# A change to a kernel

A Trainium2 kernel in raw Bass. Each change is traced through the code before it is run; then its result is given, and at the end why.

## The inputs

From the reference program:

~~~python
D_MODEL = 1024
BATCH = 1
SEQ = 256
DEPTH = 1
HEAD_DIM = 64
NSA_HEADS = 8
NSA_KV_GROUPS = 2
NSA_HPG = NSA_HEADS // NSA_KV_GROUPS
NSA_WIDTH = NSA_HEADS * HEAD_DIM
NSA_KV_COLS = NSA_KV_GROUPS * HEAD_DIM
FOX_HEADS = 8
FOX_WIDTH = FOX_HEADS * HEAD_DIM
CMP_BLOCK = 32
CMP_STRIDE = 16
CMP_HIDDEN = 256
SEL_BLOCK = 64
SEL_TOPN = 16
SEL_Q_BLOCK = 32
WINDOW = 512
Q_BLOCK = 128
N_EXPERTS = 32
TOP_K = 4
D_FF = D_MODEL
SWIGLU_LIMIT = 7.0
SWIGLU_ALPHA = 1.702
RMS_EPS = 1e-6
NEG_INF = -1e30
FORCED_SCORE = 1e9
S1 = NSA_WIDTH
S2 = S1 + 6 * NSA_KV_COLS
S3 = S2 + 3 * NSA_HEADS
S4 = S3 + 3 * FOX_WIDTH
S5 = S4 + FOX_HEADS
D_IN = S5 + 2 * D_MODEL
kernel_name = 'hybrid_nsa_fox_moe_block'
~~~

The reference program's inputs, by name, type and shape:

~~~text
x: float32 [1, 256, 1024]
g_attn: float32 [1, 1024]
w_in: float32 [1, 1024, 4896]
qn_nsa: float32 [1, 64]
kn_cmp: float32 [1, 64]
kn_sel: float32 [1, 64]
kn_win: float32 [1, 64]
pos_cmp_k: float32 [1, 32, 64]
w_ck1: float32 [1, 2048, 256]
b_ck1: float32 [1, 256]
w_ck2: float32 [1, 256, 64]
b_ck2: float32 [1, 64]
pos_cmp_v: float32 [1, 32, 64]
w_cv1: float32 [1, 2048, 256]
b_cv1: float32 [1, 256]
w_cv2: float32 [1, 256, 64]
b_cv2: float32 [1, 64]
b_nsa_gate: float32 [1, 24]
qn_fox: float32 [1, 64]
kn_fox: float32 [1, 64]
b_forget: float32 [1, 8]
w_up_nsa: float32 [1, 512, 1024]
w_up_fox: float32 [1, 512, 1024]
b_merge: float32 [1, 2048]
w_out: float32 [1, 1024, 1024]
g_mlp: float32 [1, 1024]
w_router: float32 [1, 1024, 32]
b_router: float32 [1, 32]
w_e_gate: float32 [1, 32, 1024, 1024]
b_e_gate: float32 [1, 32, 1024]
w_e_up: float32 [1, 32, 1024, 1024]
b_e_up: float32 [1, 32, 1024]
w_e_down: float32 [1, 32, 1024, 1024]
b_e_down: float32 [1, 32, 1024]
~~~

## The kernel

This version passes the check below. Parts that the changes do not touch are left out, as marked.

~~~python
import itertools
from contextlib import ExitStack
import concourse.bass as bass
from concourse import mybir
ALU = mybir.AluOpType
ACT = mybir.ActivationFunctionType
F32 = mybir.dt.float32
F32R = mybir.dt.float32r
I32 = mybir.dt.int32
AX = mybir.AxisListType
P = 128
T = 256
NT = T // P
D = 1024
KD = D // P
DH = 64
DE = DH + 1
HN = 8
G = 2
HF = 8
NC = 16
# ... lines 22 to 30 left out
RING = (3, 4, 5)
EX_ORDER = (7, 3, 6, 4, 5, 0, 1, 2)
EX_SLOTS = len(EX_ORDER)
IN_HEADS = EX_SLOTS
STEPS = 4
SLOPES = [2.0 ** (-8.0 * (h + 1) / HN) for h in range(HN)]
C_Q, C_KV = 0, 512
C_KW, C_GATE = 1024, 1280
C_FQ, C_FK, C_FV, C_FL, C_MERGE = 1304, 1816, 2328, 2840, 2848
R_GA, R_GM, R_PK, R_PV, R_BK1, R_BV1, R_BM = 0, 8, 16, 32, 48, 50, 52
R_QN, R_KC, R_KS, R_KW, R_QF, R_KF, R_ALL = 68, 69, 70, 71, 72, 73, 74
B_GATE, B_CK2, B_CV2, B_ROUTER, B_ALL = 0, 32, 96, 160, 192
def build(nc, a, out):
    with ExitStack() as ctx:
        def sb(name, shape, dt=F32):
            return ctx.enter_context(nc.sbuf_tensor(name, shape, dt))
        def sem(name):
            return ctx.enter_context(nc.semaphore(name))
        banks = [ctx.enter_context(nc.psum_tensor(f"bank{i}", [P, 512], F32)) for i in range(4)]
        bank45 = ctx.enter_context(nc.psum_tensor("bank45", [P, 2, 512], F32))
        bank67 = ctx.enter_context(nc.psum_tensor("bank67", [P, 2, 512], F32))
        PJ = [banks[0], banks[1]]
        S = [banks[2], banks[3]]
        TB = [bank45[:, 0, :], bank45[:, 1, :]]
        OB = [bank67[:, 0, :], bank67[:, 1, :]]
# ... lines 56 to 58 left out
        PROJ = [bank67[:, 0, :], bank67[:, 1, :], banks[2], banks[3]] + [banks[0], banks[1]] * 4
        LIFT = [banks[0], banks[1], banks[2], banks[3], bank67[:, 0, :], bank67[:, 1, :], banks[0], banks[1]]
        FIRST_BANKS = [banks[2], banks[0], bank67[:, 0, :], bank45[:, 0, :]]
        LOGITS = [banks[0], banks[2]]
        LAST_TURN = [TB[0], banks[2]]
        with ExitStack() as parts:
# ... lines 65 to 70 stand in the diff
            oT_hi = parts.enter_context(nc.sbuf_tensor("oT_hi", [P, 4, 2, T], F32R))
        xn = sb("xn", [P, NT, D])
# ... lines 73 to 75 left out
        with ExitStack() as parts:
            parts.enter_context(nc.sbuf_tensor("expert_rows", [P, 1536], F32))
            bias_parts = parts.enter_context(nc.sbuf_tensor("bias_parts", [P, 2, 512], F32R))
        OT_PLACE = (0, 3, 1, 2)
        heads = sb("heads", [P, 7200])
        hT = heads[:, 4096:6144].rearrange("p (k t) -> p k t", t=T)
        e_bias = heads[:, 2048:3072].rearrange("p (m n) -> p m n", m=2)
        late = ring[:, 6, :]
        work = sb("work", [P, 2304])
        vrow = rows[0:R_ALL, 3712:3712 + P]
# ... lines 86 to 89 left out
        ident = sb("ident", [P, P])
        causal = sb("causal", [P, T])
        upto = sb("upto", [P, P])
        before = upto
        ones = sb("ones", [P, P])
# ... lines 95 to 111 left out
        q_tok = rows[:, o:o + NT * HN * DH].rearrange("p (t i u d) -> p t i u d", t=NT, u=G, d=DH); o += NT * HN * DH
# ... lines 113 to 118 left out
        vs = xflat[:, 0:256].rearrange("p (t g d) -> p t g d", t=NT, g=G)
        vw = xflat[:, 256:512].rearrange("p (t g d) -> p t g d", t=NT, g=G)
        fv = xflat[:, 512:1536].rearrange("p (t h d) -> p t h d", t=NT, h=HF)
        kc_dup = xflat[:, 1536:2048].rearrange("p (t g u d) -> p t g u d", t=NT, g=G, u=2)
        vc_dup = late[:, 2048:2560].rearrange("p (t g u d) -> p t g u d", t=NT, g=G, u=2)
# ... lines 124 to 142 left out
        sq = [work[:, 512 * i:512 * i + 512] for i in range(2)]
# ... lines 144 to 148 left out
        def sm_(n, shape=None, **kw):
            v = small[:, cur[0]:cur[0] + n]
            cur[0] += n
            assert cur[0] <= 760
            return v.rearrange(shape, **kw) if shape else v
        ss = sm_(2); rr = sm_(2); minus_half = sm_(8)
        ssq = sm_(8); rrq = sm_(8)
        gates = sm_(64, "p (t n) -> p t n", t=NT)
# ... lines 157 to 162 left out
        lg = sm_(64, "p (t e) -> p t e", t=NT); top8 = sm_(16, "p (t e) -> p t e", t=NT)
        above = sm_(64, "p (t e) -> p t e", t=NT)
        tot = sm_(8)
# ... lines 166 to 171 stand in the diff
        ck64 = late[0:NC, 3456:3456 + G * DH]
        ck_sq = late[0:NC, 3600:3728]
# ... lines 174 to 176 left out
        brow = late[0:1, 1856:1856 + B_ALL]
# ... lines 178 to 189 left out
        combT = work[0:E, 1152:1408].rearrange("p (t q) -> p t q", t=NT)
        logits = work[:, 1472:1536].rearrange("p (t e) -> p t e", t=NT)
# ... lines 192 to 198 stand in the diff
        second_in, quarter_done = [sem(f"second_half_in{i}") for i in range(3)], sem("first_quarter_done")
        vrow_set, pool_step, consts_made = map(sem, ("vrow_set", "pool_step", "consts_made"))
        mean_made, inv_made = sem("mean_made"), sem("inv_made")
# ... lines 202 to 208 stand in the diff
        proj_done, proj_read_a, proj_read_v = sem("proj_done"), sem("proj_read_a"), sem("proj_read_v")
        gates_kept, gates_tanh, f_abs, f_exp, f_ln, f_neg = map(sem, (
            "gates_kept", "gates_tanh", "f_abs", "f_exp", "f_ln", "f_neg"))
        f_summed, f_placed = sem("f_summed"), sem("f_placed")
        kv_turned, blk_made, hid_done, hid_in, hid_tanh, hid_made, hid_rows, hid_turned = map(sem, (
            "kv_turned", "blk_made", "hid_done", "hid_in", "hid_tanh", "hid_made", "hid_rows", "hid_turned"))
        ck_done, ck_kept, ck_turned, ck_ready = map(sem, ("ck_done", "ck_kept", "ck_turned", "ck_ready"))
        turned, kept_a, kept_v = sem("turned"), sem("kept_a"), sem("kept_v")
        cs_done, cs_max, cs_exp, cp_made, cp_turned, cpT_made = map(sem, (
            "cs_done", "cs_max", "cs_exp", "cp_made", "cp_turned", "cpT_made"))
        s_done, s_max, p_made, p_scaled, p_turned, pT_made, o_done = map(sem, (
            "s_done", "s_max", "p_made", "p_scaled", "p_turned", "pT_made", "o_done"))
        merge_done, merge_made = sem("merge_done"), sem("merge_made")
        oT_hi_made, oT_lo_made, up_done, y_made, yT_hi_made, yT_lo_made, out_used, out_done = map(sem, (
# ... lines 223 to 244 left out
        WIDE = [([q_tok[:, t, i] for t in range(NT)], qT[:, i, :], scaled[:, 16 + i:17 + i]) for i in range(4)] \
            + [([k[:, t] for t in range(NT)], kT, gain_of(row)) for k, kT, row in ((ks_tok, ksT, R_KS), (kw_tok, kwT, R_KW))]
        N_WIDE = len(WIDE)
        UNITS = [(fk_tok, fkT, 2 * i, gain_of(R_KF)) for i in range(4)] \
# ... lines 249 to 252 left out
        INVERTED = [rr[:, 0:1], rr[:, 1:2]] + [rrq[:, 0:G]] * 4 + [rrq] * 5 + [ck_r[0:NC, :], rrq] \
            + [rr[:, 0:1], rr[:, 1:2]]
        N_INV = len(INVERTED)
        CHAIN = 2
        block = ctx.enter_context(nc.Block())
        w_in = a["w_in"][0].rearrange("(k p) n -> p k n", p=P)
# ... lines 259 to 277 left out
        slot_of = {name: RING[i % len(RING)] for i, name in enumerate(in_ring)}
        slot_of["cv1"] = IN_HEADS
        view, arrives, n_in = {}, {}, [0] * (EX_SLOTS + 1)
# ... lines 281 to 293 left out
        def low_of(j):
            if j in LOW_BY_VECTOR:
                return (lo_made_v, LOW_BY_VECTOR.index(j) + 1)
            return (lo_made, LOW_BY_GPSIMD.index(j) + 1)
# ... lines 298 to 332 left out
        def wait_block(eng, name):
            s, v = arrives[name]
            eng.wait_ge(ring_in[s], v)
# ... lines 336 to 347 left out
        ex_src = {"gate": "w_e_gate", "up": "w_e_up", "down": "w_e_down"}
        def col(ap, n):
# ... lines 350 to 365 stand in the diff
            for r0, nr, name in ((R_GM, 8, "g_mlp"), (R_BK1, 2, "b_ck1"), (R_BV1, 2, "b_cv1"), (R_BM, 16, "b_merge")):
                sp.dma_start(vrow[r0:r0 + nr, :], a[name][0].rearrange("(r n) -> r n", r=nr)).then_inc(vec_in, 16)
            for r0, name in ((R_QN, "qn_nsa"), (R_KC, "kn_cmp"), (R_KS, "kn_sel"), (R_KW, "kn_win"),
                             (R_QF, "qn_fox"), (R_KF, "kn_fox")):
                n = G if r0 in (R_QN, R_KC, R_KS, R_KW) else 1
                sp.dma_start(vrow[r0:r0 + 1, 0:n * DH].rearrange("r (u d) -> r u d", u=n),
                             a[name].unsqueeze(1).to_broadcast([1, n, DH])).then_inc(vec_in, 16)
            for r0, name in ((R_PK, "pos_cmp_k"), (R_PV, "pos_cmp_v")):
                sp.dma_start(vrow[r0:r0 + 16, :], a[name][0].rearrange("(r u) d -> r (u d)", u=2)).then_inc(vec_in, 16)
            load("kw", BLOCKS[1][1])
            load("q", BLOCKS[2][1])
            def load_late():
                sp.dma_start(w_c2[:, 0, :, :], a["w_ck2"][0].rearrange("(c p) n -> p c n", p=P)).then_inc(w_c2_in, 16)
                sp.dma_start(w_c2[:, 1, :, :], a["w_cv2"][0].rearrange("(c p) n -> p c n", p=P)).then_inc(w_c2_in, 16)
                sp.dma_start(w_r[:, :, :], a["w_router"][0].rearrange("(k p) n -> p k n", p=P)).then_inc(w_r_in, 16)
# ... lines 381 to 392 left out
            def load_quarters(h):
                s = EX_ORDER[ex_place("down", h, STEPS - 1) % EX_SLOTS]
                for i in range(2):
                    part = slice(2048 * i, 2048 * i + 2048)
                    sp.dma_start(ring[:, s, part], source("down", h, E - 1)[:, part]).then_inc((ring_in[s], last_in[h])[i], 16)
# ... lines 398 to 404 left out
            def load_as_used(m, h, e, place):
# ... lines 406 to 409 left out
                load_part(m, h, e, place, 0)
                sp.wait_ge(*user)
# ... lines 412 to 417 stand in the diff
                    sp.wait_ge(vrow_set, 1)
                    for user in ex_freed[ex_place(m, h, 0, True)]:
# ... lines 420 to 498 left out
            for c in range(2):
                for t in range(NT):
# ... lines 501 to 505 left out
                    dst = out[0, P * t:P * t + P, :].rearrange("p (h c n) -> p h c n", h=2, c=2)
# ... lines 507 to 509 left out
        def _(pool):
# ... lines 511 to 543 left out
            def invert():
                r = INVERTED[turn[0]]
# ... lines 546 to 553 stand in the diff
                                    compare_op=ALU.not_equal, fill=1.0, base=0,
                                    pattern=[[0, HN], [-1, NC]], channel_multiplier=1)
# ... lines 556 to 560 left out
            nc.gpsimd.memset(blk[0], 0.0)
            nc.gpsimd.memset(blk[1], 0.0)
# ... lines 563 to 569 stand in the diff
            for t in range(NT):
                invert()
            pool.wait_ge(last_added, 1)
            for i, (c, t, h) in enumerate(POOL_ADDS):
                o = 512 * h + 256 * c
                pool.wait_ge(spread_copied, i + 1)
                nc.gpsimd.tensor_tensor(x[:, t, o:o + 256], x[:, t, o:o + 256], by_pool[i], ALU.add).then_inc(pool_added, 1)
        @block.scalar
        def _(act):
            n = [0]
            def step(ins):
                n[0] += 1
                ins.then_inc(a_step, 1)
# ... lines 583 to 591 stand in the diff
                    wait_block(act, name)
                for w, (k, n) in parts:
                    last = nc.scalar.activation(w_hi[:, k, n], w, ACT.Copy)
                last.then_inc(hi_made, 1)
# ... lines 596 to 616 stand in the diff
                act.wait_ge(turned, n + 1)
                if n < N_WIDE:
                    _, dst, gain = WIDE[n]
                    ins = nc.scalar.activation(dst, TB[0][:, 0:T], ACT.Copy, scale=gain)
                else:
                    _, dst, h0, gain = UNITS[n - N_WIDE]
                    ins = nc.scalar.activation(dst[:, h0:h0 + 2, :], TB[0][0:DE, :].rearrange("p (h t) -> p h t", h=2), ACT.Copy,
                                               scale=gain[0:DE, :])
                ins.then_inc(kept_a, 1)
            def next_high(b):
                for k in range(KD):
                    if k < KD - 1:
                        act.wait_ge(chunk_used, (KD - 1) * b + k + 1)
                    else:
# ... lines 631 to 638 stand in the diff
                    act.wait_ge(cs_max, 1)
                    nc.scalar.activation(cp, cp, ACT.Exp).then_inc(cs_exp, 1)
                act.wait_ge(proj_done, i + 1)
                if i == 11:
                    keep_high(MERGE)
                    keep_unit_a(8)
                dve_before = i if i < 10 else 10
# ... lines 646 to 662 stand in the diff
                        nc.scalar.activation(fa[:, :, :], gates[:, :, 24:32], ACT.Abs).then_inc(f_abs, 1)
                        act.wait_ge(f_abs, 1)
                        nc.scalar.activation(fb[:, :, :], fa[:, :, :], ACT.Exp, scale=-1.0).then_inc(f_exp, 1)
# ... lines 666 to 679 stand in the diff
                                     bias=scaled[:, c:c + 1]).then_inc(merge_made, 1)
            keep_high(MERGE + 1)
# ... lines 682 to 690 left out
            def keep_high_o(mix):
                act.wait_ge(o_done, mix + 1)
                for j in range(2):
                    nc.scalar.activation(oT_hi[:, OT_PLACE[2 * mix + j]], OB[j].rearrange("p (k t) -> p k t", k=2),
                                         ACT.Copy).then_inc(oT_hi_made, 1)
# ... lines 696 to 760 left out
            for c in range(2):
                act.wait_ge(last_down, c + 1)
                nc.scalar.activation(e_y[:, 256 * c:256 * c + 256], LAST_DOWN[c][:, 256 * c:256 * c + 256], ACT.Copy).then_inc(y_kept, 1)
            for i, (c, t, h) in enumerate(POOL_ADDS):
                act.wait_ge(last_spread, 2 * NT * c + 2 * t + h + 1)
                nc.scalar.activation(by_pool[i], LAST_BANKS[c][t][h][:, 256 * c:256 * c + 256], ACT.Copy).then_inc(spread_copied, 1)
        @block.vector
        def _(dve):
# ... lines 769 to 772 left out
                dve.wait_ge(v_step, n[0])
            n_inv = [0]
# ... lines 775 to 793 stand in the diff
            keep_hT_tile(R_GA, [PJ[0], PJ[1], S[0], S[1]], 0, 0)
            def keep_low_tile(t, js=(0, 1)):
                q = slice(P * t, P * t + P)
                for j in js:
# ... lines 798 to 815 stand in the diff
            def head_mean(i, n_heads):
                dve.wait_ge(proj_read_a, i + 1)
                step(nc.vector.tensor_reduce(ssq[:, 0:n_heads], sq[i % 2][:, 0:n_heads * DH].rearrange("p (h d) -> p h d", d=DH),
                                             AX.X, ALU.add))
                nc.vector.tensor_scalar(rrq[:, 0:n_heads], ssq[:, 0:n_heads], 1.0 / DH, EPS, ALU.mult, ALU.add).then_inc(mean_made, 1)
# ... lines 821 to 836 stand in the diff
                dve.wait_ge(kv_turned, v + 1)
                tb = TB[v].rearrange("p (g t) -> p g t", g=G)
                for par in range(2):
                    lo = 64 * par
                    for half in range(2):
# ... lines 842 to 845 left out
                        dst = blk[v][lo:lo + 64, 8 * half:8 * half + 8, :, 0:NC - 1].rearrange("p m g i -> p g i m")
# ... lines 847 to 852 left out
            dve.wait_ge(gates_kept, 2)
# ... lines 854 to 858 left out
            nc.vector.tensor_tensor(fb[:, :, :], fa[:, :, :], gates[:, :, 24:32], ALU.subtract).then_inc(f_neg, 1)
            for h in range(HN):
                i, q = h % 4, slice(DH * (h // 4), DH * (h // 4) + DH)
                nc.vector.tensor_scalar(scaled[q, 16 + i:17 + i], vcol[q, R_QN:R_QN + 1], SCALE / SLOPES[h], None, ALU.mult)
# ... lines 863 to 870 stand in the diff
            scale_q(0)
            keep_low_chunks(3, (2, 3, 4, 5))
            head_mean(5, HN)
            keep_low_chunks(3, (6, 7))
# ... lines 875 to 880 stand in the diff
            keep_low_chunks(4, (2, 3))
            dve.wait_ge(hid_turned, 1)
# ... lines 883 to 893 left out
            def keep_unit(n):
                dve.wait_ge(turned, n + 1)
                if n < N_WIDE:
                    _, dst, gain = WIDE[n]
                    ins = nc.vector.tensor_scalar(dst, TB[1][:, 0:T], gain, None, ALU.mult)
                else:
                    _, dst, h0, gain = UNITS[n - N_WIDE]
# ... lines 901 to 907 left out
            nc.vector.scalar_tensor_tensor(out=hflat, in0=hid_b, scalar=1.0, in1=hid_a, op0=ALU.add, op1=ALU.mult).then_inc(hid_made, 1)
            head_scale(7, 0, HF, fk_tok[:, 1, :, 0:DH])
            dve.wait_ge(f_summed, 1)
            nc.vector.tensor_tensor(before[:, :], upto[:, :], ident[:, :], ALU.subtract).then_inc(order_made, 1)
            nc.vector.tensor_copy(b_router, OB[0][:, 32:64])
# ... lines 913 to 918 stand in the diff
            dve.wait_ge(ck_done, 1)
            step(nc.vector.tensor_copy(ck_sq, S[1][0:NC, 0:P]))
            step(nc.vector.tensor_tensor(ck_sq, ck_sq, ck_sq, ALU.mult))
            step(nc.vector.tensor_reduce(ck_ss[0:NC, :], ck_sq.rearrange("p (g d) -> p g d", g=G), AX.X, ALU.add))
            nc.vector.tensor_scalar(ck_r[0:NC, :], ck_ss[0:NC, :], 1.0 / DH, EPS, ALU.mult, ALU.add).then_inc(mean_made, 1)
# ... lines 924 to 926 left out
            dve.wait_ge(inv_made, n_inv[0] - 1)
            nc.vector.tensor_tensor(ck64.rearrange("p (g d) -> p g d", g=G), S[1][0:NC, 0:P].rearrange("p (g d) -> p g d", g=G),
                                    col(ck_r[0:NC, :], DH), ALU.mult)
            nc.vector.tensor_copy(vc16, S[1][0:NC, P:2 * P]).then_inc(ck_kept, 1)
# ... lines 931 to 934 left out
            for g in range(G):
                last = nc.vector.tensor_tensor(
                    v_block[:, :, g, :],
# ... lines 938 to 943 stand in the diff
            for t in range(NT):
                for u in range(G):
                    last = nc.vector.tensor_tensor(c4[:, t, 4 * u:4 * u + 4], S[u][:, 64 * t:64 * t + 64].rearrange("p (i c) -> p i c", c=NC),
# ... lines 947 to 952 left out
            nc.vector.tensor_tensor(c3, c3, col(csum, NC), ALU.subtract).then_inc(cs_max, 1)
# ... lines 954 to 969 left out
            def row_max(i, u):
                m = 2 * i + u
                mask, scale = causal, (-SLOPES[(i % 4) + 4 * u] if i < 8 else -1.0)
# ... lines 973 to 1191 left out
            def keep_x(i, u):
                if u % 2 == 0:
                    dst, c = ex_tail, 4
                else:
                    dst, c = ex_lead[((u + 1) // 2) % 2], 0
# ... lines 1197 to 1226 left out
            for c in range(2):
                for t in range(NT):
                    for h in range(2):
# ... lines 1230 to 1233 left out
                        nc.vector.tensor_tensor(x[:, t, o:o + 256], x[:, t, o:o + 256], LAST_BANKS[c][t][h][:, 256 * c:256 * c + 256],
                                                ALU.add).then_inc(last_added, 1)
        @block.tensor
        def _(pe):
            mm = nc.tensor.matmul
            def turn_rows(src, t, bank_list):
                for j in range(2):
                    for k in range(4):
                        c = P * (4 * j + k)
                        last = nc.tensor.transpose(bank_list[2 * t + j][:, P * k:P * k + P], src[:, t, c:c + P], ident[:, :])
                    last.then_inc(xn_turned, 1)
            pe.wait_ge(consts_made, 1)
            for _ in range(10):
                mm(OB[0][:, 0:P], ident[:, :], ident[:, :], start=True, stop=True)
# ... lines 1248 to 1255 stand in the diff
            def project(i, name, n, between={}):
                ps, t = PROJ[i], i % 2
                if i >= 4:
                    before_it = i - 3 if i < 6 else i - 1
                    pe.wait_ge(proj_read_a, before_it)
                    pe.wait_ge(proj_read_v, min(before_it, 10))
                b, q = i // 2, slice(P * t, P * t + P)
# ... lines 1263 to 1286 stand in the diff
            def turn_heads(n):
                if n >= 2:
# ... lines 1289 to 1292 left out
                else:
                    src, dst, h0, gain = UNITS[n - N_WIDE]
                    for h in range(2):
                        for t in range(NT):
                            last = nc.tensor.transpose(TB[n % 2][0:DE, 256 * h + P * t:256 * h + P * t + P],
# ... lines 1298 to 1315 stand in the diff
                        last.then_inc(chunk_used, 1)
# ... lines 1317 to 1323 stand in the diff
            for v in range(2):
                for g in range(G):
                    for t in range(NT):
                        last = nc.tensor.transpose(TB[v][:, 256 * g + P * t:256 * g + P * t + P],
                                                   (kc_dup, vc_dup)[v][:, t, g].rearrange("p u d -> p (u d)"), ident[:, :])
                last.then_inc(kv_turned, 1)
# ... lines 1330 to 1335 stand in the diff
            wait_block(pe, "ck1")
            wait_block(pe, "cv1")
# ... lines 1338 to 1346 left out
            nc.tensor.transpose(S[0][:, P:2 * P], hid_a, ident[:, :]).then_inc(hid_turned, 1)
# ... lines 1348 to 1361 left out
            for v in range(2):
                for g in range(G):
                    c0 = P * v + DH * g
# ... lines 1365 to 1376 left out
            def compressed_scores():
# ... lines 1378 to 1380 left out
                for t in range(NT):
                    for i in range(4):
                        for u in range(G):
                            c0 = 64 * t + NC * i
                            last = mm(S[u][:, c0:c0 + NC], qT[rows_of(u), i, P * t:P * t + P], kcT[rows_of(u), :], start=True, stop=True)
                last.then_inc(cs_done, 1)
            def turn_keys():
                pe.wait_ge(proj_read_v, 8)
# ... lines 1389 to 1392 left out
            pe.wait_ge(proj_read_v, 10)
            turn_heads(8)
            turn_heads(9)
            def merge(c, ks=range(KD)):
                if ks.start == 0:
                    if c >= 2:
# ... lines 1399 to 1404 stand in the diff
                    mm(PJ[c % 2][:, 0:T], w_hi[:, k, w], hT_hi[:, k, :], start=(k == 0), stop=False)
                    mm(PJ[c % 2][:, 0:T], w_hi[:, k, w], hT_lo[:, k, :], start=False, stop=False)
                    last = mm(PJ[c % 2][:, 0:T], w_lo[:, k, w], hT_hi[:, k, :], start=False, stop=(k == KD - 1))
# ... lines 1408 to 1468 left out
            def lift(c, mix):
# ... lines 1470 to 1480 left out
                ps = LIFT[c][:, T * mix:T * mix + T]
# ... lines 1482 to 1508 left out
            def out_piece(kk, t, halves=(0, 1)):
                q, w = slice(P * t, P * t + P), quarter(OUT + kk)
                for h in halves:
                    ps = (S, TB)[t][h][:, :].rearrange("p (a b) -> p a b", b=P)
# ... lines 1513 to 1782 left out
~~~

## The check

Each version is built for the chip and then run in the instruction-level simulator with its race detector on. The run must end, and the outputs must be finite and agree with the reference within bounds. A version can fail by a data race, a semaphore race, a deadlock, NaN or inf, wrong values, a read of memory that it has not written, or a refusal by the build. The simulator fills memory that was never written with NaN and refuses most reads of bytes that still belong to an earlier tile.

## Change 1, to the kernel above

~~~diff
--- before.py
+++ after.py
@@ -65,6 +65,8 @@
             w_hi, w_lo = (parts.enter_context(nc.sbuf_tensor(n, [P, KD, 512], F32R)) for n in ("w_hi", "w_lo"))
             hT_hi, hT_lo = (parts.enter_context(nc.sbuf_tensor(n, [P, KD, T], F32R)) for n in ("hT_hi", "hT_lo"))
         ring = sb("ring", [P, EX_SLOTS, 4096])
+        with ExitStack() as parts:
+            xT_hi, xT_lo = (parts.enter_context(nc.sbuf_tensor(n, [P, KD, T], F32R)) for n in ("xT_hi", "xT_lo"))
         spare = sb("spare", [P, 2, 4096])
         x = sb("x", [P, NT, D])
         with ExitStack() as parts:
@@ -166,6 +168,8 @@
         b_router = sm_(E)
         now = sm_(16)
         slopes = sm_(HN)
+        b_gate = sm_(32)
+        diag_r = work[:, 2048:2304].rearrange("p (t q) -> p t q", t=NT)
         assert cur[0] <= 760
         hid = late[:, 3072:3200].rearrange("p (v c n) -> p v c n", v=2, c=2)
         hid_a, hid_b = late[:, 3200:3328], late[:, 3328:3456]
@@ -192,7 +196,10 @@
         x_in = [sem(f"x_in{t}") for t in range(NT)]
         vec_in, small_in, ebias_in, bdown_in, out_sent = map(sem, (
             "vec_in", "small_in", "ebias_in", "bdown_in", "out_sent"))
-        gain_rows_in, kv_lead_in, w_c2_in, w_r_in = map(sem, ("gain_rows_in", "kv_lead_in", "w_c2_in", "w_r_in"))
+        gain_rows_in, w_c2_in, w_r_in = map(sem, ("gain_rows_in", "w_c2_in", "w_r_in"))
+        kv_in = [sem(f"kv_piece_in{i}") for i in range(4)]
+        diag_made, r_spread, h_scaled, hn_hi_made, hn_lo_made = map(sem, (
+            "diag_made", "r_spread", "h_scaled", "hn_hi_made", "hn_lo_made"))
         gain_turned, gain_kept = sem("gain_turned"), sem("gain_kept")
         ring_in = [sem(f"ring_in{i}") for i in range(EX_SLOTS)] + [sem("in_heads")]
         spare_in = [sem(f"spare_in{i}") for i in range(2)]
@@ -202,7 +209,7 @@
         order_made = sem("order_made")
         v_step, a_step, v_loop_step = sem("vector_step"), sem("scalar_step"), sem("vector_loop_step")
         vec_turned, vec_kept = sem("vec_turned"), sem("vec_kept")
-        xn_made, xn_turned, hT_made = sem("xn_made"), sem("xn_turned"), sem("hT_made")
+        xn_turned, hT_made = sem("xn_turned"), sem("hT_made")
         hT_hi_made, hT_lo_made = sem("hT_hi_made"), sem("hT_lo_made")
         hi_made, chunk_used = sem("hi_made"), sem("chunk_used")
         lo_made, lo_made_v = sem("low_made_by_gpsimd"), sem("low_made_by_vector")
@@ -350,16 +357,22 @@
             return ap.unsqueeze(2).to_broadcast([ap.shape[0], ap.shape[1], n])
         @block.sync
         def _(sp):
-            for t in range(NT):
+            def load_x(t):
                 sp.dma_start(x[:, t, :], a["x"][0, P * t:P * t + P, :]).then_inc(x_in[t], 16)
+            def load_kv(k0, k1, arrived):
+                sp.dma_start(view["kv"][:, k0:k1, :], w_in[:, k0:k1, C_KV:C_KV + 512]).then_inc(arrived, 16)
+            load_x(0)
+            load_kv(0, 1, kv_in[0])
+            load_kv(1, 2, kv_in[1])
+            load_x(1)
+            load_kv(2, 4, kv_in[2])
+            load_kv(4, 6, kv_in[3])
+            load_kv(6, 8, ring_in[slot_of["kv"]])
             def load(name, pieces):
                 for u, (src, c0, w) in enumerate(pieces):
                     part = slice(DH * u, DH * u + DH) if name == "up_nsa" else slice(0, P)
                     sp.dma_start(view[name][part, :, c0:c0 + w], src).then_inc(ring_in[slot_of[name]], 16)
             sp.wait_ge(vrow_set, 1)
-            sp.dma_start(vrow[R_GA:R_GA + 8, :], a["g_attn"][0].rearrange("(r n) -> r n", r=8)).then_inc(gain_rows_in, 16)
-            sp.dma_start(view["kv"][:, 0:4, :], w_in[:, 0:4, C_KV:C_KV + 512]).then_inc(kv_lead_in, 16)
-            sp.dma_start(view["kv"][:, 4:8, :], w_in[:, 4:8, C_KV:C_KV + 512]).then_inc(ring_in[slot_of["kv"]], 16)
             for c0, w, name in ((B_GATE, 24, "b_nsa_gate"), (B_GATE + 24, 8, "b_forget"), (B_CK2, DH, "b_ck2"),
                                 (B_CV2, DH, "b_cv2"), (B_ROUTER, E, "b_router")):
                 sp.dma_start(brow[:, c0:c0 + w], a[name]).then_inc(small_in, 16)
@@ -412,6 +425,8 @@
                 sp.dma_start(ring[:, EX_ORDER[n], 2048:4096], source(m, h, e)[:, 2048:4096]).then_inc(second_in[n], 16)
             def load_spares():
                 for h in range(2):
+                    if h == 0:
+                        sp.wait_ge(proj_done, 12)
                     sp.dma_start(spare[:, h, :], source("gate", h, E - STEPS)).then_inc(spare_in[h], 16)
             def expert_head(first, end):
                 for m, h in HEAD[first:end]:
@@ -546,8 +561,6 @@
                 turn[0] += 1
                 pool.wait_ge(mean_made, turn[0])
                 nc.gpsimd.tensor_tensor(r, r, minus_half[0:r.shape[0], 0:r.shape[1]], ALU.pow).then_inc(inv_made, 1)
-            for t in range(NT):
-                invert()
             step(nc.gpsimd.memset(spread[:, :], 0.0))
             nc.gpsimd.affine_select(out=spread[:, :].rearrange("p (h c) -> p h c", h=HN),
                                     in_=spread[:, :].rearrange("p (h c) -> p h c", h=HN),
@@ -563,7 +576,7 @@
             for h in range(HN):
                 nc.gpsimd.memset(slopes[:, h:h + 1], SLOPES[h])
             nc.gpsimd.memset(fq_tok[:, :, :, DH:DE], 1.0 / SCALE).then_inc(consts_made, 1)
-            for _ in range(N_INV - 2 * NT):
+            for _ in range(N_INV - NT):
                 invert()
             for j in LOW_BY_GPSIMD:
                 keep_low(pool, nc.gpsimd, j, lo_made)
@@ -583,9 +596,8 @@
                 act.wait_ge(a_step, n[0])
             def square_rows(t, squares):
                 nc.scalar.activation(squares, x[:, t, :], ACT.Square, accum_out=ss[:, t:t + 1]).then_inc(squared, 1)
-            for t in range(NT):
-                act.wait_ge(x_in[t], 16)
-                square_rows(t, heads[:, 2048 + D * t:2048 + D * t + D])
+            act.wait_ge(vrow_set, 1)
+            act.dma_start(vrow[R_GA:R_GA + 8, :], a["g_attn"][0].rearrange("(r n) -> r n", r=8)).then_inc(gain_rows_in, 16)
             def keep_high(j):
                 parts, names = split_piece(j)
                 for name in names:
@@ -596,21 +608,28 @@
             def keep_high_tile(t, j):
                 act.wait_ge(hT_made, 2 * t + j + 1)
                 k, q = slice(4 * j, 4 * j + 4), slice(P * t, P * t + P)
-                nc.scalar.activation(hT_hi[:, k, q], hT[:, k, q], ACT.Copy).then_inc(hT_hi_made, 1)
+                nc.scalar.activation(xT_hi[:, k, q], hT[:, k, q], ACT.Copy).then_inc(hT_hi_made, 1)
             def keep_high_lead(k):
-                act.wait_ge(kv_lead_in, 16)
+                act.wait_ge(kv_in[(0, 1, 2, 2, 3, 3)[k]], 16)
                 nc.scalar.activation(w_hi[:, k, :], view["kv"][:, k, :], ACT.Copy).then_inc(hi_made, 1)
             keep_high_tile(0, 0)
             keep_high_lead(0)
             keep_high_tile(0, 1)
-            for k in (1, 2, 3):
+            keep_high_lead(1)
+            keep_high_tile(1, 0)
+            keep_high_lead(2)
+            keep_high_tile(1, 1)
+            for k in (3, 4, 5):
                 keep_high_lead(k)
-            for k in (4, 5):
+            for k in (6, 7):
                 keep_high(k)
-            keep_high_tile(1, 0)
-            keep_high(6)
-            keep_high_tile(1, 1)
-            keep_high(7)
+            for t in range(NT):
+                act.wait_ge(x_in[t], 16)
+                square_rows(t, heads[:, 2048 + D * t:2048 + D * t + D])
+            def keep_high_normed(i):
+                act.wait_ge(h_scaled, i + 1)
+                ks = slice(2 * i, 2 * i + 2)
+                nc.scalar.activation(hT_hi[:, ks, :], hT[:, ks, :], ACT.Copy).then_inc(hn_hi_made, 1)
             def two(ap):
                 return ap.unsqueeze(2).to_broadcast([P, G, 2, DH])
             def keep_unit_a(n):
@@ -631,8 +650,13 @@
                         act.wait_ge(proj_done, 2 * b + 2)
                     keep_high(KD * (b + 1) + k)
             next_high(0)
+            act.wait_ge(inv_made, NT)
+            for t in range(NT):
+                last = nc.scalar.activation(diag_r[:, t, :], ident[:, :], ACT.Copy, scale=rr[:, t:t + 1])
+            last.then_inc(diag_made, 1)
             for i in range(12):
                 b, t, ps = i // 2, i % 2, PROJ[i]
+                r = rr[:, t:t + 1]
                 if t == 1 and 0 < b < 5:
                     next_high(b)
                 if i == 11:
@@ -646,17 +670,14 @@
                 if i >= 2 and b < 5:
                     act.wait_ge(proj_read_v, dve_before - 1)
                 if b == 0:
-                    if t == 0:
-                        act.wait_ge(xn_turned, 4)
                     kv = ps[:, :].rearrange("p (j g d) -> p j g d", j=4, g=G)
-                    nc.scalar.activation(kc_dup[:, t], two(kv[:, 0]), ACT.Copy)
-                    nc.scalar.activation(vc_dup[:, t], two(kv[:, 1]), ACT.Copy)
-                    nc.scalar.activation(vs[:, t], kv[:, 3], ACT.Copy)
-                    nc.scalar.activation(sq[i % 2][:, 0:P], ps[:, 256:384], ACT.Square).then_inc(proj_read_a, 1)
+                    nc.scalar.activation(kc_dup[:, t], two(kv[:, 0]), ACT.Copy, scale=r)
+                    nc.scalar.activation(vc_dup[:, t], two(kv[:, 1]), ACT.Copy, scale=r)
+                    nc.scalar.activation(vs[:, t], kv[:, 3], ACT.Copy, scale=r)
+                    nc.scalar.activation(sq[i % 2][:, 0:P], ps[:, 256:384], ACT.Square, scale=r).then_inc(proj_read_a, 1)
                 elif b == 1:
-                    nc.scalar.activation(vw[:, t], ps[:, 128:256].rearrange("p (g d) -> p g d", g=G), ACT.Copy)
-                    nc.scalar.activation(gates[:, t], ps[:, 256:288], ACT.Copy).then_inc(gates_kept, 1)
-                    nc.scalar.activation(sq[i % 2][:, 0:P], ps[:, 0:128], ACT.Square).then_inc(proj_read_a, 1)
+                    nc.scalar.activation(vw[:, t], ps[:, 128:256].rearrange("p (g d) -> p g d", g=G), ACT.Copy, scale=r)
+                    nc.scalar.activation(sq[i % 2][:, 0:P], ps[:, 0:128], ACT.Square, scale=r).then_inc(proj_read_a, 1)
                     if t == 1:
                         act.wait_ge(gates_kept, 2)
                         nc.scalar.activation(gate[:, :, :], gates[:, :, 0:24], ACT.Tanh, scale=0.5).then_inc(gates_tanh, 1)
@@ -666,14 +687,17 @@
                         act.wait_ge(f_exp, 1)
                         nc.scalar.activation(fa[:, :, :], fb[:, :, :], ACT.Ln, bias=1.0).then_inc(f_ln, 1)
                 elif b == 5:
-                    nc.scalar.activation(fv[:, t], ps[:, :].rearrange("p (h d) -> p h d", h=HF), ACT.Copy).then_inc(proj_read_a, 1)
+                    nc.scalar.activation(fv[:, t], ps[:, :].rearrange("p (h d) -> p h d", h=HF), ACT.Copy, scale=r).then_inc(proj_read_a, 1)
                 else:
-                    nc.scalar.activation(sq[i % 2], ps[:, :], ACT.Square).then_inc(proj_read_a, 1)
+                    nc.scalar.activation(sq[i % 2], ps[:, :], ACT.Square, scale=r).then_inc(proj_read_a, 1)
                 if i == 7:
                     act.wait_ge(hid_in, 1)
                     nc.scalar.activation(hid_b, hid_b, ACT.Tanh, scale=0.7978845608028654).then_inc(hid_tanh, 1)
                 if 7 <= i < 11:
                     keep_unit_a(2 * (i - 7))
+                if i == 9:
+                    for j in range(4):
+                        keep_high_normed(j)
             def keep_merge(c):
                 act.wait_ge(merge_done, c + 1)
                 nc.scalar.activation(mergeT[:, c, :], PJ[c % 2][:, 0:T], ACT.Tanh, scale=0.5,
@@ -775,19 +799,12 @@
             def row_mean(t):
                 dve.wait_ge(squared, t + 1)
                 nc.vector.tensor_scalar(rr[:, t:t + 1], ss[:, t:t + 1], 1.0 / D, EPS, ALU.mult, ALU.add).then_inc(mean_made, 1)
-            def norm_row_tile(t):
-                n_inv[0] += 1
-                dve.wait_ge(inv_made, n_inv[0])
-                nc.vector.tensor_scalar(xn[:, t, :], x[:, t, :], rr[:, t:t + 1], None, ALU.mult).then_inc(xn_made, 1)
             def keep_hT_tile(gain_col, bank_list, base, t, js=(0, 1)):
                 for j in js:
                     dve.wait_ge(xn_turned, base + 2 * t + j + 1)
                     nc.vector.tensor_tensor(hT[:, 4 * j:4 * j + 4, P * t:P * t + P],
                                             bank_list[2 * t + j][:, :].rearrange("p (k q) -> p k q", k=4),
                                             col(vcol[:, gain_col + 4 * j:gain_col + 4 * j + 4], P), ALU.mult).then_inc(hT_made, 1)
-            row_mean(0)
-            norm_row_tile(0)
-            row_mean(1)
             dve.wait_ge(gain_turned, 1)
             nc.vector.tensor_copy(vcol[:, R_GA:R_GA + KD], TB[0][:, 0:KD]).then_inc(gain_kept, 1)
             dve.wait_ge(gain_kept, 1)
@@ -798,18 +815,30 @@
                     ks = slice(4 * j, 4 * j + 4)
                     dve.wait_ge(hT_made, 2 * t + j + 1)
                     dve.wait_ge(hT_hi_made, 2 * t + j + 1)
-                    nc.vector.tensor_tensor(hT_lo[:, ks, q], hT[:, ks, q], hT_hi[:, ks, q], ALU.subtract).then_inc(hT_lo_made, 1)
+                    nc.vector.tensor_tensor(xT_lo[:, ks, q], hT[:, ks, q], xT_hi[:, ks, q], ALU.subtract).then_inc(hT_lo_made, 1)
             def keep_low_chunks(b, chunks=range(KD)):
                 for k in chunks:
                     keep_low(dve, nc.vector, KD * b + k, lo_made_v)
-            keep_low_tile(0, (0,))
-            norm_row_tile(1)
-            keep_low_tile(0, (1,))
+            keep_low_tile(0)
+            keep_low_chunks(0, (0, 1))
             keep_hT_tile(R_GA, [PJ[0], PJ[1], S[0], S[1]], 0, 1)
             keep_low_tile(1)
-            keep_low_chunks(0)
+            keep_low_chunks(0, (2, 3, 4, 5, 6, 7))
+            for t in range(NT):
+                row_mean(t)
+                n_inv[0] += 1
             keep_low_chunks(1)
+            def scale_hT(i):
+                dve.wait_ge(r_spread, 1)
+                ks = slice(2 * i, 2 * i + 2)
+                nc.vector.tensor_tensor(hT[:, ks, :], hT[:, ks, :], OB[1][:, 0:T].unsqueeze(1).to_broadcast([P, 2, T]),
+                                        ALU.mult).then_inc(h_scaled, 1)
+            def keep_low_normed(i):
+                dve.wait_ge(hn_hi_made, i + 1)
+                ks = slice(2 * i, 2 * i + 2)
+                nc.vector.tensor_tensor(hT_lo[:, ks, :], hT[:, ks, :], hT_hi[:, ks, :], ALU.subtract).then_inc(hn_lo_made, 1)
             dve.wait_ge(vec_turned, 1)
+            nc.vector.tensor_copy(b_gate, TB[0][:, P:P + 32])
             step(nc.vector.tensor_copy(vcol[:, KD:R_ALL], TB[0][:, KD:R_ALL]))
             nc.vector.tensor_scalar(scaled[:, 0:16], vcol[:, R_BM:R_BM + 16], 0.5, None, ALU.mult)
             nc.vector.tensor_scalar(scaled[:, 20:21], vcol[:, R_QF:R_QF + 1], SCALE, None, ALU.mult).then_inc(vec_kept, 1)
@@ -821,16 +850,24 @@
                 n_inv[0] += 1
             def head_scale(i, c0, n_heads, dst):
                 dve.wait_ge(inv_made, n_inv[0])
-                nc.vector.tensor_tensor(dst, PROJ[i][:, c0:c0 + n_heads * DH].rearrange("p (h d) -> p h d", d=DH),
-                                        col(rrq[:, 0:n_heads], DH), ALU.mult).then_inc(proj_read_v, 1)
+                nc.vector.scalar_tensor_tensor(out=dst, in0=PROJ[i][:, c0:c0 + n_heads * DH].rearrange("p (h d) -> p h d", d=DH),
+                                               scalar=rr[:, i % 2:i % 2 + 1], in1=col(rrq[:, 0:n_heads], DH),
+                                               op0=ALU.mult, op1=ALU.mult).then_inc(proj_read_v, 1)
+            def keep_gates(t):
+                dve.wait_ge(proj_done, 3 + t)
+                nc.vector.scalar_tensor_tensor(out=gates[:, t], in0=PROJ[2 + t][:, 256:288], scalar=rr[:, t:t + 1], in1=b_gate,
+                                               op0=ALU.mult, op1=ALU.add).then_inc(gates_kept, 1)
             head_mean(0, G)
             head_scale(0, 256, G, ks_tok[:, 0])
             head_mean(1, G)
             head_scale(1, 256, G, ks_tok[:, 1])
+            keep_gates(0)
             head_mean(2, G)
             keep_low_chunks(2, (0, 1))
             head_scale(2, 0, G, kw_tok[:, 0])
-            keep_low_chunks(2, (2, 3, 4, 5, 6, 7))
+            keep_low_chunks(2, (2, 3, 4))
+            keep_gates(1)
+            keep_low_chunks(2, (5, 6, 7))
             head_mean(3, G)
             dve.wait_ge(consts_made, 2)
             def make_blocks(v):
@@ -863,8 +900,9 @@
             def scale_q(t):
                 dve.wait_ge(inv_made, n_inv[0])
                 for u in range(G):
-                    last = nc.vector.tensor_tensor(q_tok[:, t, :, u, :], PROJ[4 + t][:, 256 * u:256 * u + 256].rearrange("p (i d) -> p i d", d=DH),
-                                                   col(rrq[:, 4 * u:4 * u + 4], DH), ALU.mult)
+                    last = nc.vector.scalar_tensor_tensor(
+                        out=q_tok[:, t, :, u, :], in0=PROJ[4 + t][:, 256 * u:256 * u + 256].rearrange("p (i d) -> p i d", d=DH),
+                        scalar=rr[:, t:t + 1], in1=col(rrq[:, 4 * u:4 * u + 4], DH), op0=ALU.mult, op1=ALU.mult)
                 last.then_inc(proj_read_v, 1)
             head_mean(4, HN)
             keep_low_chunks(3, (0, 1))
@@ -875,6 +913,8 @@
             dve.wait_ge(hid_done, 1)
             nc.vector.tensor_copy(hid_a, S[0][:, 0:P]).then_inc(hid_rows, 1)
             scale_q(1)
+            scale_hT(0)
+            scale_hT(1)
             head_mean(6, HF)
             keep_low_chunks(4, (0, 1))
             head_scale(6, 0, HF, fk_tok[:, 0, :, 0:DH])
@@ -913,6 +953,8 @@
             nc.vector.tensor_copy(fk_tok[:, :, :, DH], OB[0][:, 0:16].rearrange("p (t h) -> p t h", t=NT)).then_inc(f_placed, 1)
             head_mean(8, HF)
             keep_unit(3)
+            scale_hT(2)
+            scale_hT(3)
             keep_low_chunks(5, (0, 1))
             head_scale(8, 0, HF, fq_tok[:, 0, :, 0:DH])
             keep_low_chunks(5, (2, 3, 4, 5))
@@ -938,6 +980,8 @@
                     S[1][:, DH * g:DH * g + DH].unsqueeze(1).to_broadcast([P, 4, DH]),
                     col(own_head[:, 4 * g:4 * g + 4], DH), ALU.mult)
             last.then_inc(ck_ready, 1)
+            for i in range(4):
+                keep_low_normed(i)
             dve.wait_ge(cs_done, 1)
             c4 = cp.rearrange("p (t h c) -> p t h c", t=NT, h=HN)
             c3 = cp.rearrange("p (n c) -> p n c", c=NC)
@@ -1248,8 +1292,8 @@
             pe.wait_ge(gain_rows_in, 16)
             nc.tensor.transpose(TB[0][:, 0:KD], vrow[0:KD, :], ident[0:KD, 0:KD]).then_inc(gain_turned, 1)
             def turn_tile(t):
-                pe.wait_ge(xn_made, t + 1)
-                turn_rows(xn, t, [PJ[0], PJ[1], S[0], S[1]])
+                pe.wait_ge(x_in[t], 16)
+                turn_rows(x, t, [PJ[0], PJ[1], S[0], S[1]])
             turn_tile(0)
             for _ in range(6):
                 mm(TB[1][:, 0:P], ident[:, :], ident[:, :], start=True, stop=True)
@@ -1263,24 +1307,20 @@
                 if t == 0:
                     for k in range(KD):
                         pe.wait_ge(hi_made, KD * b + k + 1)
-                        for h in (hT_hi, hT_lo):
-                            mm(ps[:, 0:n], h[:, k, q], w_hi[:, k, 0:n], start=(k == 0 and h is hT_hi), stop=False)
+                        for h in (xT_hi, xT_lo):
+                            mm(ps[:, 0:n], h[:, k, q], w_hi[:, k, 0:n], start=(k == 0 and h is xT_hi), stop=False)
                     for k in range(KD):
                         pe.wait_ge(*low_of(KD * b + k))
-                        last = mm(ps[:, 0:n], hT_hi[:, k, q], w_lo[:, k, 0:n], start=False, stop=(k == KD - 1))
+                        last = mm(ps[:, 0:n], xT_hi[:, k, q], w_lo[:, k, 0:n], start=False, stop=(k == KD - 1))
                 else:
                     for k in range(KD):
                         if k in between:
                             between[k]()
-                        mm(ps[:, 0:n], hT_hi[:, k, q], w_hi[:, k, 0:n], start=(k == 0), stop=False)
-                        mm(ps[:, 0:n], hT_lo[:, k, q], w_hi[:, k, 0:n], start=False, stop=False)
-                        last = mm(ps[:, 0:n], hT_hi[:, k, q], w_lo[:, k, 0:n], start=False, stop=(k == KD - 1))
+                        mm(ps[:, 0:n], xT_hi[:, k, q], w_hi[:, k, 0:n], start=(k == 0), stop=False)
+                        mm(ps[:, 0:n], xT_lo[:, k, q], w_hi[:, k, 0:n], start=False, stop=False)
+                        last = mm(ps[:, 0:n], xT_hi[:, k, q], w_lo[:, k, 0:n], start=False, stop=(k == KD - 1))
                         if k < KD - 1:
                             last.then_inc(chunk_used, 1)
-                if name == "kw":
-                    pe.wait_ge(consts_made, 2)
-                    pe.wait_ge(small_in, 16 * 5)
-                    last = mm(ps[:, 256:288], ones[0:1, :], brow[:, 0:32], start=False, stop=True, skip_group_check=True)
                 last.then_inc(proj_done, 1)
             def rows_of(u):
                 return slice(DH * u, DH * u + DH)
@@ -1298,18 +1338,29 @@
                                                        src[:, t, h0 + h, :], ident[:, :])
                 last.then_inc(turned, 1)
             def project_first():
-                for t in range(NT):
-                    for k in range(KD):
-                        if (t, k) == (0, 4):
-                            turn_tile(1)
+                def by_high(t, ks):
+                    for k in ks:
                         pe.wait_ge(hi_made, k + 1)
                         pe.wait_ge(hT_lo_made, 2 * t + k // 4 + 1)
-                        for h in (hT_hi, hT_lo):
-                            mm(PROJ[t][:, :], h[:, k, P * t:P * t + P], w_hi[:, k, :], start=(k == 0 and h is hT_hi), stop=False)
+                        for h in (xT_hi, xT_lo):
+                            mm(PROJ[t][:, :], h[:, k, P * t:P * t + P], w_hi[:, k, :], start=(k == 0 and h is xT_hi), stop=False)
+                def by_low(t, k):
+                    pe.wait_ge(*low_of(k))
+                    return mm(PROJ[t][:, :], xT_hi[:, k, P * t:P * t + P], w_lo[:, k, :], start=False, stop=(k == KD - 1))
+                by_high(0, (0, 1))
+                turn_tile(1)
+                for k in (0, 1):
+                    by_low(0, k)
+                by_high(0, (2, 3))
+                by_high(1, (0, 1, 2, 3))
+                for ks in ((4, 5), (6, 7)):
+                    for t in range(NT):
+                        by_high(t, ks)
                 for k in range(KD):
-                    pe.wait_ge(*low_of(k))
                     for t in range(NT):
-                        last = mm(PROJ[t][:, :], hT_hi[:, k, P * t:P * t + P], w_lo[:, k, :], start=False, stop=(k == KD - 1))
+                        if t == 0 and k < 2:
+                            continue
+                        last = by_low(t, k)
                         if k == KD - 1:
                             last.then_inc(proj_done, 1)
                     if k < KD - 1:
@@ -1317,7 +1368,10 @@
             project_first()
             pe.wait_ge(vec_in, 16 * 12)
             pe.wait_ge(gain_kept, 1)
-            nc.tensor.transpose(TB[0][:, 0:R_ALL], vrow[:, :], ident[0:R_ALL, 0:R_ALL]).then_inc(vec_turned, 1)
+            nc.tensor.transpose(TB[0][:, 0:R_ALL], vrow[:, :], ident[0:R_ALL, 0:R_ALL])
+            pe.wait_ge(consts_made, 2)
+            pe.wait_ge(small_in, 16 * 5)
+            mm(TB[0][:, P:P + 32], ones[0:1, :], brow[:, 0:32], start=True, stop=True).then_inc(vec_turned, 1)
             project(2, "kw", 288)
             pe.wait_ge(vec_kept, 1)
             pe.wait_ge(proj_read_a, 2)
@@ -1330,6 +1384,10 @@
             project(3, "kw", 288)
             project(4, "q", 512)
             project(5, "q", 512)
+            pe.wait_ge(diag_made, 1)
+            pe.wait_ge(proj_read_a, 2)
+            pe.wait_ge(proj_read_v, 2)
+            mm(OB[1][:, 0:T], ones[:, :], diag_r.rearrange("p t q -> p (t q)"), start=True, stop=True).then_inc(r_spread, 1)
             pe.wait_ge(blk_made, 2)
             pe.wait_ge(proj_read_a, 4)
             pe.wait_ge(proj_read_v, 4)
@@ -1399,6 +1457,7 @@
                         pe.wait_ge(merge_made, c - 1)
                     else:
                         pe.wait_ge(proj_read_a, 11 + c)
+                        pe.wait_ge(hn_lo_made, 4)
                     pe.wait_ge(*low_done(MERGE + c + 1))
                 w = quarter(MERGE + c)
                 for k in ks:
~~~

### Trace

1. The hunks, in diff order.
- Buffers: `xT_hi`, `xT_lo` (8 KiB each per partition) are allocated after `ring` and released before `spare`. `b_gate` takes 32 columns of `small`, and `diag_r` is `work[:, 2048:2304]`.
- Semaphores: `kv_lead_in` and `xn_made` go. Four `kv_in` and five others come.
- sync: x and kv arrive in pieces. The gain DMA moves to scalar. `load_spares` waits `proj_done` 12 before half 0.
- gpsimd: two early `invert()` calls move into the middle loop.
- scalar: high parts of x go to `xT_hi`, squares come later, `diag_r` is built, `scale=r` is added to projection reads, the gates copy goes, and `keep_high_normed` comes at i=9.
- vector: no `norm_row_tile`. `scale_hT`, `keep_low_normed`, `keep_gates` and three-input scales come.
- tensor: x is turned directly, `project_first` is reordered, the bias matmul moves to `TB[0]`, the r spread goes to `OB[1]`, and merge waits `hn_lo_made`.

2. Does `spare` overwrite live `xT`? Two 8 KiB tensors equal the 16 KiB of `spare[:, 0, :]`. The last PE read of `xT` is in project 11. `proj_done` counts 2 from `project_first` plus 10, so `sp.wait_ge(proj_done, 12)` covers it. Half 1 lies outside. The position of `load_spares` among the sync loads is left out.

3. kv pieces: chunks 0 to 5 map through `(0, 1, 2, 2, 3, 3)` to pieces 0:1, 1:2, 2:4, 4:6. Chunks 6 and 7 wait for the block's own ring semaphore, still incremented once by 16. Each semaphore has one DMA, as the Trainium skill's DMA page asks of in-flight transfers.

4. Does the start deadlock? PE turns tile 0 (`xn_turned` 1, 2). Vector makes hT, scalar makes `xT_hi`, vector makes `xT_lo`. PE `by_high(0, (0, 1))` needs `hi_made` 2 and `hT_lo_made` 1, both produced before scalar stops at `keep_high_tile(1, 0)` (`hT_made` 3). PE then turns tile 1, so `xn_turned` reaches 4. Vector has already made low chunks 0 and 1, which `by_low` reads. In the middle, `by_high(1, ...)` needs `hT_lo_made` 3, supplied by `keep_low_tile(1)`. At the end, k=7 carries `stop` and two `proj_done` increments. For k=0 and k=1 only t=1 remains, and `last` still names a matmul. The chain advances.

5. Inversions: 2 early + (N_INV - 4) + 2 late becomes (N_INV - 2) + 2. Vector's `row_mean(0)`, `row_mean(1)` precede `head_mean`, matching `INVERTED`. `consts_made` 2 no longer waits for squares. Counts agree.

6. Removed `act.wait_ge(xn_turned, 4)`: it guarded a write over xn against PE reads of xn. PE now reads `x`; the `xflat` definition is left out.

7. Squares now land in `heads[:, 2048:4096]` after chunk 7. `cv1` uses the slot named `in_heads`; its load and waits are left out, as are other views of heads. The hT lifetime also grows until `keep_low_normed`. No conclusion can be drawn from unseen offsets.

8. `b_gate`: PE writes `TB[0][:, P:P+32]` after the transpose, and `vec_turned` sits on this later matmul. The TensorE page says matmuls complete in program order. `start=True` clears bits, not data. PSUM-input shapes for `scalar_tensor_tensor` are [P,32] or [P,n,64], with only one PSUM tensor input, which is legal.

9. r spread: ones times the diagonal gives r_q on every partition. `OB[1]` is `PROJ[1]`, and waits on `proj_read_a` 2 and `proj_read_v` 2 release it. `diag_made` is on the second copy of a FIFO engine. `h_scaled` reaches 4 after `keep_unit(3)`, which needs `turned` 4. Scalar at i=9 has just passed `turned` 5, so that wait does not cycle. Merge's `hn_lo_made` 4 follows `ck_ready`. `keep_high(MERGE)` already follows `proj_done` 12.

10. Can the gates wait cycle? Scalar at i=3 runs `next_high(1)` first, making chunks 16 to 23, then waits `gates_kept` 2. Vector reaches `keep_gates(1)` after low chunks 18 to 20 and `head_mean(2)`, all available. It does not cycle.

11. Who reads the kw banks, and when? `keep_gates(0)` waits `dve.wait_ge(proj_done, 3 + t)`, i.e. 3, then reads `PROJ[2][:, 256:288]`, which is `banks[2]`. Scalar at i=2 waits `act.wait_ge(proj_done, i + 1)`, also 3, and `proj_read_v` at 1, then reads columns 128:256 and 0:128 of that bank. Does another edge order them?

12. Vector has waited only `proj_read_a` 2 before `keep_gates(0)`; `proj_read_a` 3 is waited in the following `head_mean(2)`. Scalar waits no `gates_kept` before its i=2 reads. So nothing orders either read first. Both engines can start on the same increment. All 128 partitions are used, so every quadrant is shared.

13. The same holds at t=1: `keep_gates(1)` needs `proj_done` 4. `PROJ[3]` is `banks[3]`, and scalar's vw and Square reads there precede its `gates_kept` wait. The old code read gates on scalar itself, and vector reached the bank only after `proj_read_a`. The moved read lost that edge.

14. Is read against read harmless? The bytes are disjoint and no value is overwritten. The Trainium skill's PSUM page counts a ScalarE read with a VectorE read on one bank and quadrant as a collision, at disjoint columns too, with wrong data. Whether the race detector treats two reads this way is not settled by printed lines.

15. Reuse of those banks afterwards: the hidden-layer matmul waits `proj_read_v` 4, issued after both gate reads. No later overwrite is exposed.

16. Weighing: arithmetic, counts and the start order hold. The one unordered pair shown is `keep_gates` beside scalar's reads of banks 2 and 3. It depends on a bank check that covers reads. The forecast is a PSUM bank conflict reported as a data race, with real doubt because both are reads.

Verdict before the run: it fails with a data race (chance of passing: 47 in 100).

### Result

The version failed with a data race.

~~~text
PsumBankConflict: PSUM bank conflict (core 0): DVE READ(bank2) and the earlier Activation READ(bank2) both use PSUM bank 2, partitions 0-31, and nothing orders them: the earlier instruction is Activation instruction #35 and engine DVE is only synchronized with Activation instructions through #33.
Prior Instruction I-910 : ACT Activation out=[dt.float32@work_set:[[2304, 128], [1, 128]]] in=[dt.float32@bank2_set:[[512, 128], [1, 128]], 0, dt.float32@small_set+2:[[760, 128], [1, 1]], 0] func=ActivationFunctionType.Square  update:S[proj_read_a]++1
Current Instruction I-1501 : DVE TensorScalarPtr wait:S[proj_done]>=3 out=[dt.float32@small_set+28:[[760, 128], [1, 32]]] in=[dt.float32@bank2_set+256:[[512, 128], [1, 32]], dt.float32@small_set+2:[[760, 128], [1, 1]], dt.float32@small_set+456:[[760, 128], [1, 32]]] op0=AluOpType.mult reverse0=False op1=AluOpType.add reverse1=False apply_transpose=False is_tensor_scalar_addr=False is_scalar_tensor_tensor=True is_tensor_tensor_scan=False negate_second_output=False  update:S[gates_kept]++1
~~~

## Trying a fix

Steps 12 and 13 found it: I-1501 is `keep_gates(0)`, waiting only `proj_done` 3; I-910 is scalar's Square on bank2. Step 14's doubt is settled: reads conflict. The repair can supply `proj_read_a` 3 and, for bank 3, 4; one wait inside `keep_gates` covers both.

~~~diff
--- before.py
+++ after.py
@@ -855,5 +855,5 @@
                                                op0=ALU.mult, op1=ALU.mult).then_inc(proj_read_v, 1)
             def keep_gates(t):
-                dve.wait_ge(proj_done, 3 + t)
+                dve.wait_ge(proj_read_a, 3 + t)
                 nc.vector.scalar_tensor_tensor(out=gates[:, t], in0=PROJ[2 + t][:, 256:288], scalar=rr[:, t:t + 1], in1=b_gate,
                                                op0=ALU.mult, op1=ALU.add).then_inc(gates_kept, 1)
~~~

Scalar raises `proj_read_a` on its last read of each kw bank, after its own `proj_done` wait, so PE's writes stay ordered too. At t=1 that increment precedes scalar's wait for `gates_kept` 2, and scalar needs only `proj_read_v` 2, already supplied, so no cycle appears. The remaining risk is a fault the first stop hid: the moved squares in `heads`, or left-out users of `OB[1]` and `work`. The odds favour a pass. Chance of passing: 75 in 100.

The patched version failed with a data race.

~~~text
RaceCondition: Single-core race (core 0)
WRITE(heads) without proper synchronization with prior op READ(heads) which is DVE instruction #156, but this WRITE is only synchronized with DVE instructions through #153.
Prior Instruction I-1709 : DVE TensorTensor wait:S[hn_hi_made]>=3 out=[dt.float32r@hT_lo_set+1024:[[2048, 128], [1, 512]]] in=[dt.float32@heads_set+5120:[[7200, 128], [1, 512]], dt.float32r@hT_hi_set+1024:[[2048, 128], [1, 512]]] op=AluOpType.subtract  update:S[hn_lo_made]++1
Current Instruction I-1055 : ACT Activation wait:S[turned]>=7 out=[dt.float32@heads_set+5120:[[7200, 65], [1, 512]]] in=[dt.float32@bank45_set:[[1024, 65], [1, 512]], 0, dt.float32@vcol_set+73:[[74, 65], [1, 1]], 0] func=ActivationFunctionType.Copy  update:S[kept_a]++1
~~~

### A second try, on top of the first

The bank conflict no longer shows; another fault it hid now does. I-1709 is `keep_low_normed(2)`, reading `hT` chunks 4 and 5 at `heads` 5120 (4096 + 4 * 256). I-1055, waiting `turned` 7, is `keep_unit_a(6)` at i=10, writing 512 columns there. The change prolonged `hT` into that buffer's reuse. The write is ordered through DVE #153; #154 to #157 are likely the four `keep_low_normed` subtracts directly after `ck_ready`, #156 being the third. Scalar waits for `h_scaled` but never `hn_lo_made`. A repair must hold scalar until those reads finish. One `hn_lo_made` 4 wait before unit 6 also covers later scalar writes over any chunk. Unit 7 is likely vector's own, after `ck_ready`.

~~~diff
--- before.py
+++ after.py
@@ -694,4 +694,6 @@
                     act.wait_ge(hid_in, 1)
                     nc.scalar.activation(hid_b, hid_b, ACT.Tanh, scale=0.7978845608028654).then_inc(hid_tanh, 1)
+                if i == 10:
+                    act.wait_ge(hn_lo_made, 4)
                 if 7 <= i < 11:
                     keep_unit_a(2 * (i - 7))
~~~

Count 4 covers every `hT` read by vector. All four `hn_hi_made` increments are issued at i=9, and the subtracts wait for nothing else after `ck_ready`, which the message implies `turned` 7 already needs, so a cycle is unlikely. `proj_read_a` 11 is raised before the new wait. The risk is another reuse of `heads` or `OB[1]` behind left-out lines, or a vector unit placed over chunks 0 to 3 too early. A pass is somewhat likelier than not. Chance of passing: 71 in 100.

The patched version passed the check.

The patched version passed, so the bank conflict and the `heads` race are both cured; it was not run on a chip. For unit 6's bytes, chunks 4 and 5, `hn_lo_made` 3 would do; 4 adds the last subtract. Given up is the overlap of the gate reads with scalar's, and of `keep_unit_a(6)` with the subtracts. That unit 7 is vector's and comes late was a guess at left-out lines. The `keep_gates(1)` half was not tested alone.

## Why change 1 failed

The deciding rule is in the Trainium skill's PSUM page: two engines on one bank and quadrant need an order, even for two reads of disjoint columns. Before change 1 the gates were copied on scalar itself, in its strict FIFO queue, and vector entered the bank only after `head_mean`'s wait.

The second fault has an ordinary memory rule: a write over a reused buffer must be ordered after the last reads of it, here vector's. Before the change `hT` was last read by `keep_low_tile` in the first phase, long before the heads were turned. The late normalisation added the reads of `keep_low_normed` on vector, and no edge led from them to scalar's write.

A chip would be harmed whenever the two PSUM reads overlap: that page measured ScalarE against VectorE reads raising `PSUM_COLLISION`, mostly with wrong data. The chip was not run.

The trace in hindsight. The forecast was right. Steps 11 to 13 decided it.

The first message settles the doubt in step 14: the checker does count two reads as a bank conflict. It names bank 2 only, so step 13's twin on `banks[3]` was never reported; the patched version orders it with the same line.

Step 7 noted that `hT` now lives until `keep_low_normed`, and drew no conclusion from unseen offsets. The run of the first try showed that the stretch matters: scalar writes those bytes at i=10. No step asked what scalar writes to `heads` before the new readers finish.

The patched version passed, so the reuse that steps 2, 6 and 7 left open, and the part of the hidden-layer code behind step 15, raised no further failure in the check.

To carry over. When a PSUM read moves to another engine, check that it is ordered, before or after, against every access that the other engines make to that bank and quadrant, not just against the matmul that filled it. Disjoint columns and read-only access do not remove the need. When a change makes a buffer live longer, check also each later write over its bytes against the new last readers.
